# A change to a kernel

A Trainium2 kernel in raw Bass. Each change is traced through the code before it is run; then its result is given, and at the end why.

## The inputs

From the reference program:

~~~python
D_MODEL = 1024
BATCH = 1
SEQ = 512
DEPTH = 1
DEC_BATCH = 1
DEC_SEQ = 32
PAST_LEN = 1024
CHUNK = 64
N_META = 16
CONV_CH = 512
CONV_WIDTH = 31
SB_HEADS = 8
SB_HEAD_DIM = 64
SB_WIDTH = SB_HEADS * SB_HEAD_DIM
MIX_WIDTH = CONV_CH + SB_WIDTH
IN_WIDTH = 2 * CONV_CH + 3 * SB_WIDTH
Q_BLOCK = 128
N_GROUPS = 4
EXPERTS_PER_GROUP = 8
N_EXPERTS = N_GROUPS * EXPERTS_PER_GROUP
TOP_K = 2
D_EXPERT = 256
EPS = 1e-6
kernel_name = 'hymba_conformer_stickbreak_hmoe_stream'
_drawn_inputs = setup_inputs
def setup_inputs(seed: int = 0) -> dict:
    key = jax.random.key(seed)
    ks = jax.random.split(key, 24)
    f32 = jnp.float32
    nrm = lambda k, shape, s: jax.random.normal(k, shape, f32) * s
    return {
        'x_prompt': nrm(ks[0], (BATCH, SEQ, D_MODEL), 1.0),
        'x_sample': nrm(ks[1], (DEC_BATCH, DEC_SEQ, D_MODEL), 1.0),
        'cache_k': nrm(ks[2], (DEPTH, DEC_BATCH, PAST_LEN, SB_HEADS, SB_HEAD_DIM), 1.0),
        'cache_v': nrm(ks[3], (DEPTH, DEC_BATCH, PAST_LEN, SB_HEADS, SB_HEAD_DIM), 1.0),
        'cache_conv': nrm(ks[4], (DEPTH, DEC_BATCH, CONV_WIDTH - 1, CONV_CH), 0.5),
        'meta_tokens': nrm(ks[5], (N_META, D_MODEL), 1.0),
        'g_mix': 1.0 + nrm(ks[6], (DEPTH, D_MODEL), 0.02),
        'w_in': nrm(ks[7], (DEPTH, D_MODEL, IN_WIDTH), D_MODEL ** -0.5),
        'conv_w': nrm(ks[8], (DEPTH, CONV_WIDTH, CONV_CH), CONV_WIDTH ** -0.5),
        'conv_b': nrm(ks[9], (DEPTH, CONV_CH), 0.02),
        'conv_ln_g': 1.0 + nrm(ks[10], (DEPTH, CONV_CH), 0.02),
        'conv_ln_b': nrm(ks[11], (DEPTH, CONV_CH), 0.02),
        'g_sb': 1.0 + nrm(ks[12], (DEPTH, SB_WIDTH), 0.02),
        'w_out': nrm(ks[13], (DEPTH, MIX_WIDTH, D_MODEL), MIX_WIDTH ** -0.5),
        'g_ffn': 1.0 + nrm(ks[14], (DEPTH, D_MODEL), 0.02),
        'w_router_group': nrm(ks[15], (DEPTH, D_MODEL, N_GROUPS), D_MODEL ** -0.5),
        'b_router_group': nrm(ks[16], (DEPTH, N_GROUPS), 0.01),
        'w_router_expert': nrm(ks[17], (DEPTH, D_MODEL, N_EXPERTS), D_MODEL ** -0.5),
        'b_router_expert': nrm(ks[18], (DEPTH, N_EXPERTS), 0.01),
        'w_expert_in': nrm(ks[19], (DEPTH, N_EXPERTS, D_MODEL, 2 * D_EXPERT), D_MODEL ** -0.5),
        'w_expert_out': nrm(ks[20], (DEPTH, N_EXPERTS, D_EXPERT, D_MODEL), D_EXPERT ** -0.5),
        'g_final': 1.0 + nrm(ks[21], (D_MODEL,), 0.02),
    }
def setup_inputs(seed=0):
    import zlib
    import numpy as np
    out = dict(_drawn_inputs(seed))
    spreads = {}
    factors = {'conv_ln_b': 3.663,
     'g_ffn': 2.726,
     'b_router_group': 8.0,
     'b_router_expert': 4.091,
     'g_final': 2.749}
    for name, (base, spread) in spreads.items():
        noise = np.random.default_rng([zlib.crc32(name.encode()), seed]).standard_normal(out[name].shape)
        drawn = base * np.exp(spread * noise) if base else spread * noise
        out[name] = __import__('jax').numpy.asarray(drawn.astype(out[name].dtype))
    for name, factor in factors.items():
        out[name] = (out[name] * factor).astype(out[name].dtype)
    return out
~~~

## The kernel

This version passes the check below. Parts that the changes do not touch are left out, as marked.

~~~python
from contextlib import ExitStack
import concourse.bass as bass
from concourse import mybir
ALU = mybir.AluOpType
ACT = mybir.ActivationFunctionType
AX = mybir.AxisListType
F32 = mybir.dt.float32
F32R = mybir.dt.float32r
BF16 = mybir.dt.bfloat16
I32 = mybir.dt.int32
U32 = mybir.dt.uint32
P = 128
D = 1024
KD = D // P
CC = 512
NI = CC // P
HEADS, HD = 8, 64
# ... lines 18 to 22 left out
ROWS = [P, P, P, P, COLS - 4 * P]
NC = len(ROWS)
TAPS = 31
HIST = TAPS - 1
UW = HIST + TP + HIST + TS
US = HIST + TP
EPS = 1e-6
NEG = -1.0e30
ZCLAMP = 30.0
NG, EPG, NE, FE = 4, 8, 32, 256
TILE = 64
NTILE = COLS // TILE
# ... lines 35 to 46 stand in the diff
MORE_TURNED, MORE_XT, MORE_GU, MORE_SIL, MORE_ACT, MORE_ACT_TURNED, MORE_ACT_T, MORE_ROWS, MORE_SCALED = range(1, 10)
MORE = MORE_SCALED
def build(nc, x_prompt, x_sample, cache_k, cache_v, cache_conv, meta, g_mix, w_in, conv_w, conv_b,
          ln_g, ln_b, g_sb, w_out, g_ffn, w_rg, b_rg, w_re, b_re, w_ei, w_eo, g_fin,
          y_p, y_s, nk_p, nv_p, ncv_p, nk_s, nv_s, ncv_s):
    with ExitStack() as ctx:
        def sb(name, shape, dt=F32):
            return ctx.enter_context(nc.sbuf_tensor(name, shape, dt))
        def sem(name):
            return ctx.enter_context(nc.semaphore(name))
# ... lines 57 to 64 left out
        cw = sb("cw", [P, 8192])
# ... lines 66 to 84 left out
        stat = sb("stat", [P, 48])
# ... lines 86 to 92 left out
        ckt = cw[:, 0:4096].rearrange("p (i s) -> p i s", i=NI)
        cv = cw[:, 4096:8192].rearrange("p (b c) -> p b c", b=8)
        wout = cw[:, :].rearrange("p (k n) -> p k n", k=8)
# ... lines 96 to 131 left out
        wi = [t[:, 0:4096].rearrange("p (k n) -> p k n", k=KD) for t in slots]
        wo = [t[:, 4096:6144].rearrange("p (k n) -> p k n", k=2) for t in slots]
        xg = [cw[:, 1024 * b:1024 * b + 1024] for b in range(3)]
        yg = [cw[:, 3072 + 1024 * b:4096 + 1024 * b] for b in range(3)]
        rest = lowf[:, 12288:14256]
        xt = [t.rearrange("p (k t) -> p k t", k=KD) for t in (cw[:, 6144:7168], cw[:, 7168:8192], rest[:, 0:1024])]
# ... lines 138 to 140 left out
        tab = rest[:, 1536:1536 + 4 * PAIRS].rearrange("p (g f) -> p g f", f=4)
# ... lines 142 to 145 left out
        fill = cw[:, 0:576]
        def late(lo, n):
            return cw[:, 3072 + lo:3072 + lo + n]
# ... lines 149 to 180 left out
        y0 = [part(1024 * c, 1024) for c in range(NC)]
        y1 = [part(5120 + 1024 * c, 1024) for c in range(NC)]
        yo = [part(10240 + 1024 * c, 1024) for c in range(NC)]
        gfn = part(15360, 1024)
# ... lines 185 to 188 left out
        x_loaded = [sem(f"x_loaded{c}") for c in range(NC)]
        vec_loaded = sem("vec_loaded")
        convw_loaded = sem("convw_loaded")
        hist_loaded = sem("hist_loaded")
        win_loaded = [sem(f"win_loaded{s}") for s in range(WSLOTS)]
        wv_loaded = [sem(f"wv_loaded{q}") for q in range(4)]
        ck_loaded = sem("ck_loaded")
        cv_loaded = sem("cv_loaded")
        wout_loaded = sem("wout_loaded")
# ... lines 198 to 203 stand in the diff
        var_ready = sem("var_ready")
        rstd_ready = sem("rstd_ready")
        ssq_ready = sem("ssq_ready")
        h_ready = sem("h_ready")
        h_turned = sem("h_turned")
        ht_ready = sem("ht_ready")
        small_turned = sem("small_turned")
        small_ready = sem("small_ready")
# ... lines 212 to 252 left out
        res_done = sem("res_done")
# ... lines 254 to 275 left out
        zero_ready = sem("zero_ready")
# ... lines 277 to 284 left out
        gu_done = sem("gu_done")
# ... lines 286 to 292 left out
        more_free = sem("more_free")
        more_loaded = sem("more_loaded")
        more_idx = sem("more_idx")
        more_gathered = sem("more_gathered")
        more_chain = sem("more_chain")
        more_scattered = sem("more_scattered")
        experts_done = sem("experts_done")
        y_loaded = [sem(f"y_loaded{c}") for c in range(NC)]
        gfn_loaded = sem("gfn_loaded")
# ... lines 302 to 315 stand in the diff
        for unit, (q0, p0, blocks) in enumerate([(S0, 32, 9), (512, 0, 5)]):
            for n in range(blocks):
                own = n == 0
                b = blocks - 1 - n
                st = dict(unit=unit, n=HEADS * 32, first=own, last=n == blocks - 1,
                          rows=(p0, p0 + 32) if own else (0, P), q0=q0, p0=p0, b=b, own=own)
                few.append(st)
        for h in range(HEADS):
            for b in range(3, -1, -1):
# ... lines 325 to 341 left out
        sums = [sum(not st["last"] for st in steps[:s + 1]) for s in range(NS)]
        unit_bank = lambda unit: 6 + unit if unit < 2 else 4 + unit % 2
        block = ctx.enter_context(nc.Block())
        def pair_loop(eng, step, tail=0):
            for g in range(RING):
                step(g, g, 0)
            rounds = (PAIRS - tail) // RING
            with eng.Fori(1, rounds) as n:
                for s in range(RING):
                    step(n * RING + s, s, n)
            for g in range(rounds * RING, PAIRS):
                step(g, g % RING, g // RING)
        def peeled(g):
            return isinstance(g, int)
        def by_partition(t, k):
            return t.rearrange("p (q k) -> p k q", k=k)
        def each_further_tile(eng, tile, before=lambda: None):
            eng.wait_ge(ent_ready, 1)
            most = eng.value_load(cnt[0:1, NE:NE + 1], min_val=0, max_val=COLS)
            with eng.If(most > TILE):
# ... lines 362 to 364 left out
                with eng.Fori(0, NE) as e:
                    tokens = eng.value_load(cnt[0:1, bass.ds(e, 1)], min_val=0, max_val=COLS)
                    with eng.If(tokens > TILE):
                        tiles = eng.snap((tokens + (TILE - 1)) // TILE, min_val=2, max_val=NTILE)
                        with eng.Fori(1, tiles) as t:
# ... lines 370 to 372 left out
        def _(sp):
# ... lines 374 to 438 left out
            def load_wi(g, s, half):
                q = 2 * s + half
                if not peeled(g) or g >= RING:
                    sp.wait_ge(gu_done, g - RING + 1)
                e = bass.ds(g * 2 + half, 1)
                sp.dma_start(wi[q], w_ei[0, e].rearrange("a (p k) n -> p (a k) n", p=P)).then_inc(wi_loaded[q], 16)
            def load_wo(g, s):
                if not peeled(g) or g >= RING:
                    sp.wait_ge(y_done, g - RING + 1)
                for half in range(2):
                    q = 2 * s + half
                    e = bass.ds(g * 2 + half, 1)
                    sp.dma_start(wo[q], w_eo[0, e].rearrange("a (p k) n -> p (a k) n", p=P)).then_inc(wo_loaded[q], 16)
            load_wi(0, 0, 0)
            load_wi(0, 0, 1)
            for c in range(NC):
                if c == 4:
                    sp.wait_ge(res_done, NC)
# ... lines 457 to 459 left out
                if c == 0:
                    load_wo(0, 0)
                elif c < 3:
                    load_wi(1, 1, c - 1)
                elif c == 3:
                    load_wo(1, 1)
            sp.wait_ge(logit_done, NC)
            sp.wait_ge(h2_stored[0], 16 * 3)
            sp.wait_ge(gathered[0], 16)
            load_wi(2, 2, 1)
            sp.wait_ge(h2_stored[1], 16 * 2)
            sp.wait_ge(tab_ready, 2)
            load_wo(2, 2)
            def step(g, s):
                load_wi(g, s, 0)
                load_wi(g, s, 1)
# ... lines 476 to 486 stand in the diff
                sp.wait_ge(more_free, n + 1)
                sp.dma_start(more_tab, tab_dram[bass.ds(t * (TILE * NE), TILE * NE), :].rearrange(
                    "(s m) f -> s m f", m=NE)[:, bass.ds((e % 2) * PAIRS + e // 2, 1), :].rearrange(
                    "s m f -> s (m f)")).then_inc(more_loaded, 16)
                sp.dma_start(wi[0], w_ei[0, bass.ds(e, 1)].rearrange("a (p k) n -> p (a k) n", p=P)).then_inc(more_loaded, 16)
                sp.dma_start(wo[0], w_eo[0, bass.ds(e, 1)].rearrange("a (p k) n -> p (a k) n", p=P)).then_inc(more_loaded, 16)
            each_further_tile(sp, more)
            sp.wait_ge(experts_done, 1)
            for c in range(NC):
                for k, dst in enumerate((y0[c], y1[c])):
                    lo = k * COLS + P * c
                    if c < 4:
                        sp.dma_start(dst, y_dram[lo:lo + P, :]).then_inc(y_loaded[c], 16)
                    else:
# ... lines 501 to 510 stand in the diff
                    sp.dma_start(y_p[0, P * c - META:P * c + P - META], yo[c]).then_inc(yo_stored, 16)
                else:
                    sp.dma_start(y_p[0, SEQ - META:SEQ], yo[c][0:16, :]).then_inc(yo_stored, 16)
                    sp.dma_start(y_s[0], yo[c][32:64, :]).then_inc(yo_stored, 16)
            sp.wait_ge(yo_stored, 16 * 6)
        @block.gpsimd
        def _(pool):
            done = [0]
# ... lines 519 to 545 left out
            def root(t):
                roots[0] += 1
                pool.wait_ge(var_ready, roots[0])
                pool.tensor_tensor(t, t, nhalf[0:t.shape[0], :].broadcast_to(list(t.shape)), ALU.pow).then_inc(rstd_ready, 1)
            for c in range(NC):
                root(stat[0:ROWS[c], 24 + c:25 + c])
# ... lines 552 to 572 left out
            for s, st in enumerate(steps):
# ... lines 574 to 576 left out
                if 1 <= i < NI:
# ... lines 578 to 580 left out
                    pool.tensor_tensor(lnt, yc[:, 0, :] if i == 1 else lnt, yc[:, i, :], ALU.add).then_inc(ln_summed, 1)
                i = s - LN_STEP - 3
                if 1 <= i < NI:
# ... lines 584 to 586 left out
                    pool.tensor_tensor(lnr, lnsq[:, 0, :] if i == 1 else lnr, lnsq[:, i, :], ALU.add).then_inc(ln_summed, 1)
# ... lines 588 to 592 left out
                if "h" in st:
# ... lines 594 to 597 left out
                    else:
                        pool.wait_ge(cs_ready, sums[st["before"]["s"]])
                        pool.tensor_copy(new[:, c0:c0 + P], el[s % 3][:, 0:P])
                        pool.tensor_tensor(new[:, c0 + P:512], old[:, c0 + P:512], el[s % 3][:, P:n],
                                           ALU.add).then_inc(cs_ready, 1)
# ... lines 603 to 607 left out
                else:
                    pool.wait_ge(el_ready, s + 1)
                    pool.wait_ge(cs_ready, sums[st["before"]["s"]])
                    pool.tensor_tensor(new[:, 0:n], old[:, 0:n], el[s % 3][:, 0:n], ALU.add).then_inc(cs_ready, 1)
            root(stat_o[:, 0:4 * HEADS])
            root(stat_o[0:64, 4 * HEADS:5 * HEADS])
            pool.wait_ge(res_done, 1)
            def iota(out, pattern, base=0, by_partition=0):
                pool.iota(out, pattern, base=base, channel_multiplier=by_partition,
                          allow_small_or_imprecise_dtypes=True).then_inc(zero_ready, 1)
            iota(io32, [[1, NE]])
            iota(colid, [[P, NC]], by_partition=1)
            iota(fall4, [[-1, NG]], base=NG)
            iota(iotile, [[32, 2], [1, 8], [8, 4]])
            iota(ecol, [[1, PAIRS], [PAIRS, 2]])
            pool.memset(lg[:, 4, :], 0.0).then_inc(zero_ready, 1)
# ... lines 624 to 635 stand in the diff
            pool.wait_ge(zero_ready, EARLY_CONST + 3)
            def gather(g, s):
                if not peeled(g) or g >= RING:
                    pool.wait_ge(xg_turned, g - RING + 1)
                pool.tensor_copy(idx[s], tab[:, bass.ds(g, 1), 0:1].rearrange("p a f -> p (a f)")).then_inc(idx_ready, 1)
                pool.wait_ge(idx_ready, g + 1)
                pool.sem_inc(pool_passed, 1)
                pool.indirect_dma_start(
                    out=xg[s], out_offset=None, in_=h2_dram,
                    in_offset=bass.IndirectOffsetOnAxis(ap=idx[s].bitcast(U32), axis=0),
                    bounds_check=COLS - 1, oob_is_err=False).then_inc(gathered[s], 16)
            def gates(g, s):
                if not peeled(g) or g >= RING:
                    pool.wait_ge(yg_ready, g - RING + 1)
                if peeled(g) and g == 0:
                    pool.wait_ge(tab_ready, 2)
                pool.tensor_copy(gat[s], tab[:, bass.ds(g, 1), 2:3].rearrange("p a f -> p (a f)")).then_inc(gat_ready, 1)
            def scatter(g, s, n):
                if not peeled(g) or g >= RING:
# ... lines 655 to 663 left out
            def step(g, s, n):
# ... lines 665 to 673 left out
            for g in range(LAG, 3 * RING):
                step(g, g % RING, g // RING)
            with pool.Fori(3, PAIRS // RING) as n:
                for s in range(RING):
                    step(n * RING + s, s, n)
            for g in range(PAIRS // RING * RING, PAIRS):
                step(g, g % RING, g // RING)
            for g in range(PAIRS - LAG, PAIRS):
                if g + RING < PAIRS:
                    gates(g + RING, g % RING)
                scatter(g, g % RING, g // RING)
            for b in range(3):
                pool.wait_ge(scattered[b], 16 * len(range(b, PAIRS, 3)))
# ... lines 687 to 705 left out
            def table():
# ... lines 707 to 710 left out
                for k in range(2):
                    for c in range(NC):
                        w = ROWS[c]
                        pool.indirect_dma_start(
                            out=tab_dram, out_offset=bass.IndirectOffsetOnAxis(ap=adr[k][0:w, c:c + 1].bitcast(U32), axis=0),
                            in_=ent[k][0:w, c, :], in_offset=None, bounds_check=COLS * NE - 1,
                            oob_is_err=False).then_inc(tab_stored, 16)
                pool.wait_ge(tab_stored, 16 * 2 * NC)
# ... lines 719 to 738 stand in the diff
            pe.wait_ge(vec_loaded, 16 * 5)
            pe.transpose(ps[:, 7, 0:24], vecrow[0:24, :], ident[0:24, 0:24]).then_inc(small_turned, 1)
            def turn_input(c):
                w = ROWS[c]
                pe.wait_ge(h_ready, c + 1)
                if c >= 2:
                    pe.wait_ge(ht_ready, c - 1)
                pt = ps[:, 2 * (c % 2):2 * (c % 2) + 2, :].rearrange("p b (k t) -> p (b k) t", t=P)
# ... lines 747 to 784 left out
            for j in range(16):
# ... lines 786 to 793 left out
                for half in range(2):
                    cols = slice(HALF * half, HALF * half + HALF)
                    for k in range(KD):
                        for m, (w, h) in enumerate(((w_hi[j % HSLOTS], ht_hi), (w_hi[j % HSLOTS], ht_lo), (w_lo[j % WSLOTS], ht_hi))):
                            mm = pe.matmul(ps[:, 2 * (j % 2) + half, 0:HALF], w[:, k, :],
# ... lines 799 to 879 left out
            def mean():
                pe.wait_ge(o_ready, max(ended[0], ended[1]))
                pe.wait_ge(ln_summed, NI - 1)
                for half in range(2):
                    mm = pe.matmul(ps[:, 6 + half, 0:HALF], nones[:, :], lnt[:, HALF * half:HALF * half + HALF],
                                   start=True, stop=True)
                mm.then_inc(mean_done, 1)
            def variance():
                pe.wait_ge(ln_summed, 2 * (NI - 1))
                for half in range(2):
                    mm = pe.matmul(ps[:, 6 + half, 0:HALF], nones[:, :], lnr[:, HALF * half:HALF * half + HALF],
# ... lines 891 to 923 left out
            def project(c, ks, ns=range(2)):
                w = ROWS[c]
                if w < P:
                    for k in ks:
# ... lines 928 to 931 left out
                    mm.then_inc(res_done, 1)
                    return
                for n in ns:
                    for k in ks:
# ... lines 936 to 938 left out
                if ks.stop == KD and ns.stop == 2:
                    mm.then_inc(res_done, 1)
# ... lines 941 to 990 left out
            def table(c):
# ... lines 992 to 996 left out
                for half in range(2):
                    for k in range(2):
                        mm = pe.matmul(ps[TILE * half:TILE * half + TILE, 6, 0:2 * PAIRS], place[c][0:w, k, :],
                                       entry[c][0:w, k].rearrange("p f (g h) -> p h f g", h=2)[:, half],
# ... lines 1001 to 1003 left out
            def gate_table():
                pe.wait_ge(gentry_ready, NC)
                for c in range(NC):
                    w = ROWS[c]
                    for half in range(2):
                        for k in range(2):
                            mm = pe.matmul(ps[TILE * half:TILE * half + TILE, 7, 0:PAIRS], place[c][0:w, k, :],
                                           gentry[c][0:w, k].rearrange("p (g h) -> p h g", h=2)[:, half],
# ... lines 1012 to 1051 left out
            def turn(g, s, n):
                pe.wait_ge(gathered[s], n * 16 + 16)
                if not peeled(g) or g >= 1:
                    pe.wait_ge(xt_ready, g)
                for k in range(KD):
                    mm = pe.transpose(ps[:, k // 4, P * (k % 4):P * (k % 4) + P], xg[s][:, P * k:P * k + P], ident[:, :])
                mm.then_inc(xg_turned, 1)
            def gate_up(g, s, n):
                for half in range(2):
                    pe.wait_ge(wi_loaded[2 * s + half], n * 16 + 16)
                pe.wait_ge(xt_ready, g + 1)
                if peeled(g) and g == 2:
                    pe.wait_ge(tab_ready, 2)
# ... lines 1065 to 1070 stand in the diff
                                       start=k == 0, stop=k == KD - 1, skip_group_check=True)
                mm.then_inc(gu_done, 1)
            def turn_act(g):
                pe.wait_ge(act_ready, g + 1)
                if not peeled(g) or g >= 1:
                    pe.wait_ge(act_t_ready, g)
                for k in range(2):
                    mm = pe.transpose(ps[:, 6, P * k:P * k + P], gact[:, P * k:P * k + P], ident[:, :])
                mm.then_inc(act_turned, 1)
            def down(g, s, n):
                for half in range(2):
                    pe.wait_ge(wo_loaded[2 * s + half], n * 16 + 16)
                pe.wait_ge(act_t_ready, g + 1)
                if not peeled(g) or g >= 1:
# ... lines 1085 to 1087 left out
                for m in range(2):
                    for k in range(2):
                        for half in range(2):
                            mm = pe.matmul(ps[TILE * half:TILE * half + TILE, 4 + m, :],
                                           gact_t[:, k, TILE * half:TILE * half + TILE],
                                           wo[2 * s + half][:, k, 512 * m:512 * m + 512], start=k == 0, stop=k == 1,
                                           skip_group_check=True)
                mm.then_inc(y_done, 1)
            def step(g, s, n):
                gate_up(g, s, n)
                if not (peeled(g) and g == PAIRS - 1):
                    turn(g + 1, (s + 1) % RING, n if s + 1 < RING else n + 1)
# ... lines 1100 to 1106 stand in the diff
                for k in range(KD):
                    mm = pe.transpose(ps[:, k // 4, P * (k % 4):P * (k % 4) + TILE], xg[0][0:TILE, P * k:P * k + P],
                                      ident[0:TILE, 0:TILE])
                mm.then_inc(more_chain, 1)
                pe.wait_ge(more_chain, n * MORE + MORE_XT)
                pe.sem_inc(pe_passed, 1)
                for k in range(KD):
                    mm = pe.matmul(ps[0:TILE, 2, :], xt[0][:, k, 0:TILE], wi[0][:, k, :],
                                   start=k == 0, stop=k == KD - 1)
# ... lines 1116 to 1131 left out
        def _(act):
            def square_sum(out, src, acc):
                return act.activation(out, src, ACT.Square, accum_out=acc)
            def sumsq_input(c):
# ... lines 1136 to 1139 left out
                square_sum(sq1[0:w, :], x[0:w, c, :], stat[0:w, c:c + 1]).then_inc(ssq_ready, 1)
# ... lines 1141 to 1174 left out
            for i in range(NI):
                act.wait_ge(proj_done, 9 + 2 * i)
                act.activation(kt[:, i, :].rearrange("p (a t) -> p a t", a=2), ps[:, 0:2, 0:HALF], ACT.Copy).then_inc(qk_done, 1)
# ... lines 1178 to 1180 left out
                act.activation(qt[:, i, :].rearrange("p (a t) -> p a t", a=2), ps[:, 2:4, 0:HALF], ACT.Copy,
                               scale=HD ** -0.5).then_inc(qk_done, 1)
# ... lines 1183 to 1195 left out
            for s in range(NS + 2):
# ... lines 1197 to 1206 left out
                if s == LN_STEP + 11:
# ... lines 1208 to 1210 left out
                    act.activation(lnr, lnr, ACT.Exp, scale=-0.5).then_inc(lnr_done, 1)
# ... lines 1212 to 1216 left out
            for i in range(NI):
                act.wait_ge(norm_ready, i + 1)
                act.activation(mixt[:, i, :], yc[:, i, :], ACT.Silu, bias=vt[:, 16 + i:17 + i],
                               scale=vt[:, 12 + i:13 + i]).then_inc(mixa_ready, 1)
# ... lines 1221 to 1234 left out
            def sumsq_x2(c):
# ... lines 1236 to 1239 left out
                if w == P:
                    square_sum(sq2[0:w, :], x[0:w, c, :], stat[0:w, 8 + c:9 + c]).then_inc(ssq2_ready, 1)
                    return
                square_sum(sq2[0:w, 0:512], x[0:w, c, 0:512], stat[0:w, 8 + c:9 + c]).then_inc(ssq2_ready, 1)
                act.wait_ge(x2_ready, NC + 1)
                square_sum(sq2[0:w, 512:1024], x[0:w, c, 512:1024], stat[0:w, 45:46]).then_inc(ssq2_ready, 1)
# ... lines 1246 to 1260 left out
            def silu(g, s):
                act.wait_ge(gu_done, g + 1)
                if not peeled(g) or g >= 1:
# ... lines 1264 to 1266 left out
            def gated_rows(g, s, n):
                act.wait_ge(y_done, g + 1)
                act.wait_ge(gat_ready, g + 1)
                if not peeled(g) or g >= RING:
                    act.wait_ge(scattered[s], n * 16)
                act.activation(yg[s].rearrange("p (m n) -> p m n", m=2), ps[:, 4:6, :],
                               ACT.Copy, scale=gat[s]).then_inc(yg_ready, 1)
            def step(g, s, n):
                silu(g, s)
                gated_rows(g, s, n)
            pair_loop(act, step, tail=1)
            def more(n, e, t):
                act.wait_ge(more_chain, n * MORE + MORE_GU)
                act.activation(gact[0:TILE, :].rearrange("p (k q) -> p k q", k=2), by_partition(ps[0:TILE, 2, 0:FE], 2),
                               ACT.Silu).then_inc(more_chain, 1)
                act.wait_ge(more_chain, n * MORE + MORE_ROWS)
                act.activation(yg[0][0:TILE].rearrange("p (m n) -> p m n", m=2), ps[0:TILE, 4:6, :], ACT.Copy,
                               scale=more_tab[:, 2:3]).then_inc(more_chain, 1)
            each_further_tile(act, more)
            for c in range(NC):
                w = ROWS[c]
                act.wait_ge(sum_ready, c + 1)
# ... lines 1289 to 1297 stand in the diff
            rooted = [0]
            def halves(t):
                return t.rearrange("p (a t) -> p a t", a=2)
            def link(ins):
                chain[0] += 1
                ins.then_inc(dve_chain, 1)
                dve.wait_ge(dve_chain, chain[0])
            def rstd(dst, src, scale):
                dve.tensor_scalar(dst, src, scale, EPS, ALU.mult, ALU.add).then_inc(var_ready, 1)
                rooted[0] += 1
                dve.wait_ge(rstd_ready, rooted[0])
            def scale_input(c):
                w = ROWS[c]
                dve.wait_ge(ssq_ready, c + 1)
                rstd(stat[0:w, 24 + c:25 + c], stat[0:w, c:c + 1], 1.0 / D)
                if c >= 2:
                    dve.wait_ge(h_turned, c - 1)
                dve.tensor_scalar(h1[c % 2][0:w, :], x[0:w, c, :], stat[0:w, 24 + c:25 + c], None,
# ... lines 1316 to 1329 left out
            for c in range(NC):
                cols = slice(P * c, P * c + ROWS[c])
                dve.wait_ge(ht_ready, c + 1)
                dve.tensor_copy(ht_hi[:, :, cols], ht[:, :, cols]).then_inc(ht_hi_ready, 1)
            for c in range(NC):
                cols = slice(P * c, P * c + ROWS[c])
# ... lines 1336 to 1338 left out
            def tap(i, j):
                if j == 0:
                    link(dve.tensor_scalar(conv[:, i, :], u[:, i, 0:CW], cwt[:, i, 0:1], None, ALU.mult))
                else:
                    link(dve.scalar_tensor_tensor(conv[:, i, :], u[:, i, j:j + CW], cwt[:, i, j:j + 1],
                                                  conv[:, i, :], ALU.mult, ALU.add))
                if j == TAPS - 1:
                    for dst, src in ((yc[:, i, 0:TP], conv[:, i, 0:TP]), (yc[:, i, S0:COLS], conv[:, i, US:US + TS])):
                        dve.tensor_scalar(dst, src, vt[:, 8 + i:9 + i], None, ALU.add).then_inc(yc_ready, 1)
# ... lines 1348 to 1360 left out
            def deviation(i):
# ... lines 1362 to 1364 left out
                dve.scalar_tensor_tensor(halves(yc[:, i, :]), ps[:, 6:8, 0:HALF], 1.0 / CC,
                                         halves(yc[:, i, :]), ALU.mult, ALU.add).then_inc(dev_ready, 1)
            def variances():
                dve.wait_ge(var_done, 1)
                dve.tensor_scalar(halves(lnv), ps[:, 6:8, 0:HALF], -1.0 / CC, EPS, ALU.mult, ALU.add).then_inc(lnv_ready, 1)
            def refine(j):
# ... lines 1371 to 1376 left out
                elif j == 2:
                    link(dve.tensor_scalar(lnt, lnt, -0.5, 1.5, ALU.mult, ALU.add))
# ... lines 1379 to 1432 left out
            for lo, w, cc in ((0, P, slice(0, 4)), (0, 64, slice(4, 5))):
# ... lines 1434 to 1436 left out
                link(dve.tensor_reduce(st8, osq[0:w, cc, :].rearrange("p c (h d) -> p (c h) d", d=HD), AX.X, ALU.add))
# ... lines 1438 to 1455 left out
            def residual(c):
                w = ROWS[c]
                dve.wait_ge(res_done, c + 1)
                if w == P:
                    dve.tensor_tensor(x[0:w, c, :].rearrange("p (a n) -> p a n", a=2), x[0:w, c, :].rearrange("p (a n) -> p a n", a=2),
                                      ps[0:w, 4 + 2 * (c % 2):6 + 2 * (c % 2), :], ALU.add).then_inc(x2_ready, 1)
                else:
                    for n in range(2):
                        cols = slice(512 * n, 512 * n + 512)
                        dve.tensor_tensor(x[0:w, c, cols], x[0:w, c, cols], ps[w * n:w * n + w, 4 + n, :], ALU.add).then_inc(x2_ready, 1)
            def normed_h2(c):
# ... lines 1467 to 1471 left out
                def times_gain(ks):
                    return dve.tensor_tensor(h.rearrange("p (k q) -> p k q", k=KD)[:, ks], by_partition(x[0:w, c, :], KD)[:, ks],
                                             by_partition(gff[0:w, :], KD)[:, ks], ALU.mult)
                dve.wait_ge(x2_ready, c + 1 if w == P else NC + 1)
                link(times_gain(slice(0, KD // 2)))
                dve.wait_ge(ssq2_ready, c + 1)
                if w == P:
                    dve.tensor_scalar(stat[0:w, 32 + c:33 + c], stat[0:w, 8 + c:9 + c], 1.0 / D, EPS, ALU.mult, ALU.add).then_inc(var_ready, 1)
                else:
                    link(dve.tensor_scalar(stat[0:w, 8 + c:9 + c], stat[0:w, 8 + c:9 + c], 1.0 / D, EPS, ALU.mult, ALU.add))
                    dve.wait_ge(ssq2_ready, c + 2)
                    dve.scalar_tensor_tensor(stat[0:w, 32 + c:33 + c], stat[0:w, 45:46], 1.0 / D, stat[0:w, 8 + c:9 + c],
                                             ALU.mult, ALU.add).then_inc(var_ready, 1)
                link(times_gain(slice(KD // 2, KD)))
                rooted[0] += 1
                dve.wait_ge(rstd_ready, rooted[0])
                dve.tensor_scalar(h, h, stat[0:w, 32 + c:33 + c], None, ALU.mult).then_inc(h2_ready, 1)
            def choose(c):
                w = ROWS[c]
                lgg, lge = lg[0:w, c, 0:NG], lg[0:w, c, NG:NG + NE]
                dve.wait_ge(logit_done, c + 1)
                link(dve.tensor_tensor(lg[0:w, c, :], ps[0:w, 2 + c % 2, 0:36], bias36[0:w, :], ALU.add))
                link(dve.tensor_reduce(gmax[0:w, c:c + 1], lgg, AX.X, ALU.max))
                link(dve.scalar_tensor_tensor(gscore[0:w], lgg, gmax[0:w, c:c + 1], fall4[0:w], ALU.is_equal, ALU.mult))
                link(dve.tensor_reduce(gfirst[0:w], gscore[0:w], AX.X, ALU.max))
                link(dve.tensor_scalar(gother[0:w], gscore[0:w], gfirst[0:w], 1.0, ALU.is_equal, ALU.subtract))
                le3 = lge.rearrange("p (g e) -> p g e", g=NG)
                link(dve.scalar_tensor_tensor(le3, gother[0:w].unsqueeze(2).broadcast_to([w, NG, EPG]), -NEG, le3,
                                              ALU.mult, ALU.add))
                link(dve.max(top8[0:w, c, :], lge))
                link(dve.max_index(at8[0:w, :], top8[0:w, c, :], lge))
                link(dve.tensor_scalar(picked[0:w, :], at8[0:w, 0:2], beyond[0:w, c:c + 1], None, ALU.add))
                link(dve.tensor_tensor(pick[c][0:w], io32[0:w].unsqueeze(1).broadcast_to([w, 2, NE]),
                                       picked[0:w].unsqueeze(2).broadcast_to([w, 2, NE]), ALU.is_equal))
                dve.tensor_tensor(mb[0:w, NE * c:NE * c + NE], pick[c][0:w, 0, :], pick[c][0:w, 1, :], ALU.add).then_inc(picks_ready, 1)
            def place_at(c):
# ... lines 1508 to 1510 left out
                if c < 2:
                    for k in range(2):
                        link(dve.tensor_tensor(few32[0:w], pos, pick[c][0:w, k, :], ALU.mult))
                        ins = dve.tensor_reduce(at[0:w, c, k:k + 1], few32[0:w], AX.X, ALU.add)
                        if k == 0:
                            link(ins)
                else:
                    t = tmp[0:w, 0:2 * NE].rearrange("p (k e) -> p k e", k=2)
                    link(dve.tensor_tensor(t, pos.unsqueeze(1).broadcast_to([w, 2, NE]), pick[c][0:w], ALU.mult))
                    ins = dve.tensor_reduce(at[0:w, c, :], t, AX.X, ALU.add)
                ins.then_inc(at_ready, 1)
                dve.wait_ge(at_ready, c + 1)
            def places(c):
                w = ROWS[c]
                dve.tensor_tensor(place[c][0:w], iotile[0:w].unsqueeze(1).broadcast_to([w, 2, TILE]),
                                  at[0:w, c, :].unsqueeze(2).broadcast_to([w, 2, TILE]), ALU.is_equal).then_inc(places_ready, 1)
            def entries(c):
                w = ROWS[c]
                dve.tensor_tensor(entry[c][0:w], pick[c][0:w].unsqueeze(2).broadcast_to([w, 2, 2, NE]),
                                  low2[0:w, c].unsqueeze(3).broadcast_to([w, 2, 2, NE]), ALU.mult).then_inc(entries_ready, 1)
            dve.wait_ge(router_loaded, 16 * 5)
            residual(0)
            dve.wait_ge(zero_ready, EARLY_CONST)
            link(dve.tensor_scalar(beyond, colid, float(TP), BIGF, ALU.is_ge, ALU.mult))
            link(dve.scalar_tensor_tensor(beyond, colid, float(S0), beyond, ALU.is_lt, ALU.mult))
            link(dve.tensor_scalar(low2.rearrange("p c k f -> p c (k f)"), wide(colid, 4), -BIGF, None, ALU.add))
            link(dve.tensor_scalar(low2[:, :, 1, 1], low2[:, :, 1, 1], float(COLS), None, ALU.add))
            normed_h2(0)
            residual(1)
            normed_h2(1)
            residual(2)
            normed_h2(2)
            choose(0)
            choose(1)
            place_at(0)
            residual(3)
            place_at(1)
            normed_h2(3)
# ... lines 1549 to 1560 stand in the diff
            entries(4)
            place_at(4)
            places(4)
            dve.tensor_tensor(c3(gex), lg[:, :, 0:NG], wide(gmax, NG), ALU.subtract).then_inc(gsub_ready, 1)
            m1, m2 = top8[:, :, 0], top8[:, :, 1]
            gsum, esum, t0, e2, pg, p1, p2 = (sm[:, 5 * k:5 * k + 5] for k in range(7))
            g12 = sm[:, 40:40 + 2 * NC].rearrange("p (c k) -> p c k", c=NC)
            dve.tensor_tensor(e2, m2, m1, ALU.subtract).then_inc(gsub_ready, 1)
            dve.tensor_tensor(c3(ex), lg[:, :, NG:NG + NE], m1.unsqueeze(2).broadcast_to([P, NC, NE]), ALU.subtract).then_inc(gsub_ready, 1)
            dve.wait_ge(tab_summed, 1)
            sums2 = ps[:, 6, 0:2 * PAIRS].rearrange("p (f g) -> p g f", f=2)
            dve.tensor_scalar(tab[:, :, 0:2], sums2, BIGF, None, ALU.add).then_inc(tab_ready, 1)
            dve.wait_ge(gexp_ready, 2)
            link(dve.tensor_reduce(gsum, c3(gex), AX.X, ALU.add))
            link(dve.reciprocal(pg, gsum))
            dve.wait_ge(eexp_ready, 1)
            link(dve.tensor_reduce(esum, c3(ex), AX.X, ALU.add))
            link(dve.reciprocal(p1, esum))
            link(dve.tensor_tensor(p2, e2, p1, ALU.mult))
            link(dve.tensor_tensor(t0, p1, p2, ALU.add))
# ... lines 1581 to 1588 left out
            def further_tiles():
                dve.wait_ge(zero_ready, EARLY_CONST + 3)
                for k in range(2):
                    link(dve.tensor_copy(ent[k][:, :, 0], colid))
                    link(dve.tensor_scalar(ent[k][:, :, 1], colid, float(COLS * k), None, ALU.add))
# ... lines 1594 to 1598 left out
                link(dve.tensor_reduce(ad, t5, AX.X, ALU.add))
                link(dve.scalar_tensor_tensor(ad, at, float(NE), ad, ALU.mult, ALU.add))
                for k in range(2):
                    link(dve.tensor_tensor(adr[k], ad[:, :, k], beyond, ALU.add))
# ... lines 1603 to 1606 left out
            def gates_in():
                dve.wait_ge(gates_summed, 1)
                dve.tensor_copy(tab[:, :, 2:3], ps[:, 7, 0:PAIRS].unsqueeze(2)).then_inc(tab_ready, 1)
            def copy_xt(g, s):
                dve.wait_ge(xg_turned, g + 1)
                if not peeled(g) or g >= RING:
                    dve.wait_ge(gu_done, g - RING + 1)
# ... lines 1614 to 1618 left out
            def copy_act_t(g):
                dve.wait_ge(act_turned, g + 1)
                if not peeled(g) or g >= 1:
                    dve.wait_ge(y_done, g)
                dve.tensor_copy(gact_t, ps[:, 6, 0:2 * P].rearrange("p (k t) -> p k t", k=2)).then_inc(act_t_ready, 1)
            def step(g, s, n):
                gate_times_up(g, s)
                copy_act_t(g)
                if not (peeled(g) and g == PAIRS - 1):
# ... lines 1628 to 1631 left out
            pair_loop(dve, step, tail=1)
            def more(n, e, t):
                dve.wait_ge(more_chain, n * MORE + MORE_TURNED)
                dve.tensor_copy(xt[0][:, :, 0:TILE], ps[:, 0:2, :].rearrange("p b (k t) -> p (b k) t", t=P)[:, :, 0:TILE]).then_inc(more_chain, 1)
                dve.wait_ge(more_chain, n * MORE + MORE_SIL)
                ga = gact[0:TILE, :].rearrange("p (k q) -> p k q", k=2)
                dve.tensor_tensor(ga, ga, by_partition(ps[0:TILE, 2, FE:2 * FE], 2), ALU.mult).then_inc(more_chain, 1)
                dve.wait_ge(more_chain, n * MORE + MORE_ACT_TURNED)
                dve.tensor_copy(gact_t[:, :, 0:TILE], ps[:, 6, 0:2 * P].rearrange("p (k t) -> p k t", k=2)[:, :, 0:TILE]).then_inc(more_chain, 1)
# ... lines 1641 to 1651 stand in the diff
                dve.wait_ge(ssq3_ready, c + 1)
                dve.tensor_scalar(stat[0:w, 40 + c:41 + c], stat[0:w, 16 + c:17 + c], 1.0 / D, EPS, ALU.mult, ALU.add).then_inc(var_ready, 1)
# ... lines 1654 to 1661 stand in the diff
            dve.wait_ge(gfn_loaded, 16)
            before = rooted[0]
            add_experts(0)
            for c in range(NC):
                if c + 1 < NC:
                    add_experts(c + 1)
                mean_square(c)
                if c >= 1:
                    norm_out(c - 1)
# ... lines 1671 to 1692 left out
~~~

## The check

Each version is built for the chip and then run in the instruction-level simulator with its race detector on. The run must end, and the outputs must be finite and agree with the reference within bounds. A version can fail by a data race, a semaphore race, a deadlock, NaN or inf, wrong values, a read of memory that it has not written, or a refusal by the build. The simulator fills memory that was never written with NaN and refuses most reads of bytes that still belong to an earlier tile. The race detector takes semaphore waits and drains, with what follows from them, as order. Queue order serves between TensorE's matmuls and transposes, except in the row-tile case below; on another engine it does not order a compute instruction's write after an earlier compute instruction's read, whatever the distance. It also counts as data races, when nothing orders them, two engines on one PSUM bank and 32-partition quadrant, reads included; two matmuls from different row tiles of one tiling mode into one bank and quadrant; and two Pool instructions in which different Q7 cores both read or both write the same 16 partitions, the cores being counted from each operand's start partition. A wait on an engine's compute instruction covers its earlier compute instructions. Most reads of SBUF or PSUM bytes last written under another tensor's name are refused, padding included.

## Change 1, to the kernel above

~~~diff
--- before.py
+++ after.py
@@ -35,12 +35,11 @@
 BIGF = 65536.0
 PAIRS = NE // 2
 RING = 3
+HALVED = 2
 TAPS_EARLY = (13, 13, 13, 50)
 TAPS_STEP = 2
 LN_STEP = 24
 LAG = 5
-POOL_ADDS = ()
-POOL_NORMS = ()
 WSLOTS = 6
 WARM = 12
 HSLOTS = 3
@@ -198,6 +197,8 @@
         router_loaded = sem("router_loaded")
         wi_loaded = [sem(f"wi_loaded{q}") for q in range(2 * RING)]
         wo_loaded = [sem(f"wo_loaded{q}") for q in range(2 * RING)]
+        wi_rest_loaded = {2 * (g % RING) + half: sem(f"wi_rest_loaded{2 * (g % RING) + half}")
+                          for g in range(PAIRS - HALVED, PAIRS) for half in range(2)}
         const_ready = sem("const_ready")
         pool_chain = sem("pool_chain")
         dve_chain = sem("dve_chain")
@@ -302,14 +303,10 @@
         sum_ready = sem("sum_ready")
         ssq3_ready = sem("ssq3_ready")
         yo_ready = sem("yo_ready")
-        yo2_ready = sem("yo2_ready")
-        scaled = sem("scaled")
         yo_stored = sem("yo_stored")
-        y01_ready = sem("y01_ready")
         lnl_done = sem("lnl_done")
         lnr_done = sem("lnr_done")
         lnv_ready = sem("lnv_ready")
-        ROOTS_BEFORE = NC + 2 + NC
         N_CONST = 16
         EARLY_CONST = 9
         few, many = [], []
@@ -476,11 +473,18 @@
                 load_wo(g, s)
             for g in range(RING, 2 * RING):
                 step(g, g % RING)
-            with sp.Fori(2, PAIRS // RING) as n:
+            with sp.Fori(2, PAIRS // RING - 1) as n:
                 for s in range(RING):
                     step(n * RING + s, s)
-            for g in range(PAIRS // RING * RING, PAIRS):
+            for g in range((PAIRS // RING - 1) * RING, PAIRS - HALVED):
                 step(g, g % RING)
+            for g in range(PAIRS - HALVED, PAIRS):
+                sp.wait_ge(gu_done, g - RING + 1)
+                for ks, landed in ((slice(0, KD // 2), wi_loaded), (slice(KD // 2, KD), wi_rest_loaded)):
+                    for half in range(2):
+                        q = 2 * (g % RING) + half
+                        sp.dma_start(wi[q][:, ks], w_ei[0, 2 * g + half].rearrange("(p k) n -> p k n", p=P)[:, ks]).then_inc(landed[q], 16)
+                load_wo(g, g % RING)
             sp.wait_ge(y_done, PAIRS - 2)
             sp.dma_start(gfn, g_fin.rearrange("(a d) -> a d", a=1).broadcast_to([P, D])).then_inc(gfn_loaded, 16)
             def more(n, e, t):
@@ -501,10 +505,7 @@
                         sp.dma_start(dst[0:16, :], y_dram[lo:lo + 16, :]).then_inc(y_loaded[c], 16)
                         sp.dma_start(dst[32:64, :], y_dram[lo + 32:lo + 64, :]).then_inc(y_loaded[c], 16)
             for c in range(NC):
-                if c in POOL_NORMS:
-                    sp.wait_ge(yo2_ready, POOL_NORMS.index(c) + 1)
-                else:
-                    sp.wait_ge(yo_ready, c + 1 - sum(q < c for q in POOL_NORMS))
+                sp.wait_ge(yo_ready, c + 1)
                 if c == 0:
                     sp.dma_start(y_p[0, 0:P - META], yo[c][META:P, :]).then_inc(yo_stored, 16)
                 elif c < 4:
@@ -624,12 +625,13 @@
             pool.memset(top8[:, 4, :], 0.0).then_inc(zero_ready, 1)
             pool.memset(pick[4], 0.0).then_inc(zero_ready, 1)
             pool.memset(early(258, NC + 2 * NC), 0.0).then_inc(zero_ready, 1)
-            for c in range(NC):
-                root(stat[0:ROWS[c], 32 + c:33 + c])
-            pool.wait_ge(res_done, NC)
-            pool.memset(cw[:, 0:3072], 0.0).then_inc(zero_ready, 1)
             pool.memset(ent[0], 0.0).then_inc(zero_ready, 1)
             pool.memset(ent[1], 0.0).then_inc(zero_ready, 1)
+            for c in range(NC):
+                if c == 4:
+                    pool.wait_ge(res_done, NC)
+                    pool.memset(cw[:, 0:3072], 0.0).then_inc(zero_ready, 1)
+                root(stat[0:ROWS[c], 32 + c:33 + c])
             pool.wait_ge(tab_ready, 1)
             pool.wait_ge(h2_stored[0], 16 * 3)
             pool.wait_ge(h2_stored[1], 16 * 2)
@@ -719,20 +721,8 @@
                 pool.sem_inc(more_free, 1)
             each_further_tile(pool, more, table)
             pool.sem_inc(experts_done, 1)
-            def scale_out(c):
-                pool.wait_ge(scaled, POOL_NORMS.index(c) + 1)
-                pool.wait_ge(gfn_loaded, 16)
-                pool.tensor_tensor(yo[c], yo[c], gfn, ALU.mult).then_inc(yo2_ready, 1)
-            for c in range(NC):
-                w = ROWS[c]
-                if c in POOL_ADDS:
-                    pool.wait_ge(y_loaded[c], 32)
-                    pool.tensor_tensor(y0[c][0:w, :], y0[c][0:w, :], y1[c][0:w, :], ALU.add).then_inc(y01_ready, 1)
-                if c >= 1:
-                    root(stat[0:ROWS[c - 1], 39 + c:40 + c])
-                if c - 2 in POOL_NORMS:
-                    scale_out(c - 2)
-            root(stat[0:ROWS[4], 44:45])
+            for c in range(NC):
+                root(stat[0:ROWS[c], 40 + c:41 + c])
         @block.tensor
         def _(pe):
             pe.wait_ge(const_ready, N_CONST)
@@ -1065,6 +1055,9 @@
                 if not peeled(g) or g >= RING:
                     pe.wait_ge(act_ready, g - RING + 1)
                 for k in range(KD):
+                    if peeled(g) and g >= PAIRS - HALVED and k == KD // 2:
+                        for half in range(2):
+                            pe.wait_ge(wi_rest_loaded[2 * s + half], 16)
                     for half in range(2):
                         mm = pe.matmul(ps[TILE * half:TILE * half + TILE, GU_BANK[s], :],
                                        xt[s][:, k, TILE * half:TILE * half + TILE], wi[2 * s + half][:, k, :],
@@ -1100,7 +1093,7 @@
                 turn_act(g)
                 down(g, s, n)
             turn(0, 0, 0)
-            pair_loop(pe, step, tail=1)
+            pair_loop(pe, step, tail=4)
             def more(n, e, t):
                 pe.wait_ge(more_gathered, n * 16 + 16)
                 pe.sem_inc(pe_passed, 1)
@@ -1289,9 +1282,6 @@
                 if c >= 1:
                     act.wait_ge(ssq3_ready, c)
                 square_sum(sq3[0:w, :], x[0:w, c, :], stat[0:w, 16 + c:17 + c]).then_inc(ssq3_ready, 1)
-                if c - 1 in POOL_NORMS:
-                    act.wait_ge(rstd_ready, ROOTS_BEFORE + c)
-                    act.activation(yo[c - 1], x[:, c - 1, :], ACT.Copy, scale=stat[:, 39 + c:40 + c]).then_inc(scaled, 1)
         @block.vector
         def _(dve):
             chain = [0]
@@ -1549,12 +1539,14 @@
             choose(2)
             residual(4)
             normed_h2(4)
+            choose(3)
             place_at(2)
-            for c in range(3):
+            for c in range(2):
                 places(c)
                 entries(c)
-            choose(3)
             choose(4)
+            places(2)
+            entries(2)
             place_at(3)
             places(3)
             entries(3)
@@ -1641,11 +1633,8 @@
             each_further_tile(dve, more)
             def add_experts(c):
                 w = ROWS[c]
-                if c in POOL_ADDS:
-                    dve.wait_ge(y01_ready, POOL_ADDS.index(c) + 1)
-                else:
-                    dve.wait_ge(y_loaded[c], 32 if c < 4 else 64)
-                    link(dve.tensor_tensor(y0[c][0:w, :], y0[c][0:w, :], y1[c][0:w, :], ALU.add))
+                dve.wait_ge(y_loaded[c], 32 if c < 4 else 64)
+                link(dve.tensor_tensor(y0[c][0:w, :], y0[c][0:w, :], y1[c][0:w, :], ALU.add))
                 dve.tensor_tensor(x[0:w, c, :], x[0:w, c, :], y0[c][0:w, :], ALU.add).then_inc(sum_ready, 1)
             def mean_square(c):
                 w = ROWS[c]
@@ -1654,8 +1643,6 @@
                 rooted[0] += 1
             def norm_out(c):
                 w = ROWS[c]
-                if c in POOL_NORMS:
-                    return
                 dve.wait_ge(rstd_ready, before + c + 1)
                 dve.scalar_tensor_tensor(yo[c][0:w, :], x[0:w, c, :], stat[0:w, 40 + c:41 + c], gfn[0:w, :],
                                          ALU.mult, ALU.mult).then_inc(yo_ready, 1)
~~~

### Trace

1. Hunks in order.
 - Constants: `HALVED = 2` added, `POOL_ADDS`/`POOL_NORMS` removed.
 - Semaphores: four `wi_rest_loaded` added. `yo2_ready`, `scaled`, `y01_ready` and `ROOTS_BEFORE` removed.
 - SP: `Fori(2, PAIRS // RING - 1)`; pairs 14 and 15 load `wi` in two k-halves; the output wait becomes `yo_ready >= c + 1`.
 - Pool: `ent` memsets move before the second-norm roots; the `cw[:, 0:3072]` memset moves before root 4; the last roots are rewritten.
 - PE: `gate_up` gains a wait at `k == 4`; the pair loop gets `tail=4`.
 - ACT: the `POOL_NORMS` branch goes.
 - DVE: `choose(3)` moves before `place_at(2)`, `places(2)`/`entries(2)` move after `choose(4)`; the `POOL_*` branches go.

2. Removed names. Both tuples were empty, so `if c in POOL_ADDS`, `if c in POOL_NORMS` and `if c - 1 in POOL_NORMS` never ran. Every printed wait on `yo2_ready`, `scaled` and `y01_ready` goes with its increment. The old SP wait reduced to `yo_ready >= c + 1 - 0`, the same value as now. The old tail roots were c=1..4 on columns 40..43 with `ROWS[c-1]`, then column 44 with `ROWS[4]`; the new loop gives columns 40..44 with `ROWS[c]`. The five roots are identical.

3. SP loop cover. PAIRS=16, RING=3. `load_wi(0..2)` come first, then 3..5, `Fori(2, 4)` gives 6..11, the Python loop `range(12, 14)` gives 12 and 13, and the new loop 14 and 15. Each pair is loaded once.

4. Do the new semaphores match their users? Pair 14 has slot 2, so keys 4 and 5; pair 15 has slot 0, so keys 0 and 1. The dict holds {4, 5, 0, 1}, all distinct. Each receives one DMA increment of 16, and PE waits for 16. For `wi_loaded[4]` the loads are g = 2, 5, 8, 11, 14, so the first half at g=14 brings it to 80; PE waits `n * 16 + 16` with n=4, which is 80. For `wi_loaded[0]` the loads are 0, 3, 6, 9, 12, 15, giving 96 against n=5. The two half-loads in flight use different semaphores, as the Trainium skill's DMA page advises for transfers whose partial completions could otherwise fill one count. No ambiguous count arises.

5. Are the half operands right? `wi[q][:, ks]` is [128, 4, 512]. `w_ei[0, 2 * g + half]` is [1024, 512], viewed as `p k n` with k=8 and cut by the same `ks`. The row map is the full load's `(p k)`, and dim 0 still carries the partitions. Each partition's source run is 4·512·4 = 8192 bytes, contiguous. Both halves of `k` are written before their readers: k=0..3 under `wi_loaded`, k=4..7 under `wi_rest_loaded`.

6. May the slot be overwritten? `sp.wait_ge(gu_done, g - RING + 1)` is 12 for g=14, so pair 11, the last user of slot 2, is finished; it is 13 for g=15, so pair 12 is finished. `load_wo` follows with its own `y_done` wait. SP waits only on pairs three back, and PE for pair 14 needs only loads that then issue. No cycle.

7. PE loop. With `tail=4`, rounds = 12 // 3 = 4: peeled 0..2, `Fori(1, 4)` gives 3..11, then peeled 12..15 with n = 4, 4, 4, 5. Pairs 14 and 15 are therefore Python integers and meet the new `if`; with `tail=1`, pair 14 would have been inside the loop. At g=14, s=2, `turn(15, 0, 5)` waits `gathered[0] >= 96`, the sixth gather into slot 0. At g=15 the turn is skipped. DVE and ACT keep `tail=1`, but their semaphore numbers go by g, so differing unrolling does not matter.

8. Does the mid-group wait upset PSUM? It sits between k=3 and k=4 of the two groups in `GU_BANK[s]`. The halves write partitions 0:64 and 64:128, hence different quadrants. Each starts once at k=0, and the PSUM page ties clearing to the quadrants written. ACT reads only after `gu_done`, which comes from the last matmul. Waiting alters no accumulation bits.

9. `zero_ready`. Five iotas, then `lg`, `top8`, `pick[4]` and `early` give 9 = `EARLY_CONST`. Increments 10 and 11 are now the `ent` memsets, 12 the `cw` memset. The printed waits are 9 in DVE before `beyond`, and 12 before the gathers and in `further_tiles`. Both keep their meaning, and all increments come from Pool. A left-out wait for exactly 10 would be the only kind affected; none is printed.

10. Is the `cw` memset early? `wout` covers all of `cw` and is read by `project`. The memset still follows `pool.wait_ge(res_done, NC)`, and the fifth increment comes from the last projection. It writes columns 0:3072 only; `late` and `yg` begin at 3072. Gathers into `xg` come after `zero_ready >= 12`.

11. Does Pool's wait close a circle? Roots 0..3 come first, so `normed_h2(3)` can end before it. `res_done` 5 needs the fifth projection, which `residual(4)` also needs, and `residual(4)` precedes `normed_h2(4)` and its root on DVE. Root 4 could never run before `res_done` 5. No cycle follows.

12. Are the `ent` bytes free? Their placement is left out. Formerly the memsets followed `res_done` NC; now only `res_done` 1 and the attention roots precede them. `ent` is read by Pool's `table()` after the pair loop, so it cannot lie in `late` or other `cw` space that `xg`, `yg` and `xt` rewrite; the region holding `wout` is thereby excluded. Another tenant still being read cannot be excluded by the printed lines. The early memsets at the same point show that such freed space exists.

13. DVE reorder, data. `choose(3)` waits `logit_done >= 4`, and its bank is 3. Its scratch (`gscore`, `gother`, `at8`, `picked`) is chained by `link`, and only the last write to `mb` is left open, on its own columns. `place_at(2)` reads `pick[2]`, linked in `choose(2)`. `places(2)` needs `at[:, 2, :]`, completed by `dve.wait_ge(at_ready, c + 1)`. `places_ready` and `entries_ready` still count 0, 1, 2, 3, 4 in order.

14. Can PE now write a position bank that DVE reads? `picks_ready` 4 now comes before `place_at(2)`, so PE's rank product for chunk 3 may overlap that read. The same distance already existed: `choose(1)` precedes `place_at(0)`, and formerly `choose(4)` preceded `place_at(3)`. So chunk c+1 running against chunk c had to be guarded for those cases, by alternate banks or a wait. `choose(4)` still follows `place_at(2)`, so the distance never reaches two. The bank itself is left out.

15. Could the reorder deadlock? `choose(3)` now needs logits 3 before `at_ready` 3, and `choose(4)` needs logits 4 before `entries_ready` 3. A cycle would need PE to put a wait for `place_at(2)` before logits 3, or `table(2)` before logits 4. PE's call order is left out. Logits depend on `h2`, produced by `normed_h2(3)` and `normed_h2(4)`, both earlier on DVE, so no printed line requires such an order.

16. Weighing. The halved loads, the unrolling, the counts and the memset order all close on printed lines. What remains is possible, not shown: PE's hidden order against the new DVE order (deadlock), then the hidden `ent` placement (race). The riskiest new access, the k=4..7 read of `wi`, is closed by `pe.wait_ge(wi_rest_loaded[2 * s + half], 16)` reached through `tail=4`. The forecast is a pass.

Verdict before the run: it passes the check (chance of passing: 80 in 100).

### Result

The version passed the check. It also gave the right result on a Trainium2 chip.

## Why change 1 passed

A near version failed with a semaphore race:

~~~text
SemaphoreRace: PE (I-3482) waits for semaphore $126 wi_loaded4 >= 80, which can be met by SP (I-300) (incremented it to 80) and also by SP (I-302) (incremented it to 96): on hardware the wait may pass after either.
~~~

From that version to this one (the hunks that bear on the fault; 7 others are left out):

~~~diff
--- before.py
+++ after.py
@@ -200,4 +198,6 @@
         wi_loaded = [sem(f"wi_loaded{q}") for q in range(2 * RING)]
         wo_loaded = [sem(f"wo_loaded{q}") for q in range(2 * RING)]
+        wi_rest_loaded = {2 * (g % RING) + half: sem(f"wi_rest_loaded{2 * (g % RING) + half}")
+                          for g in range(PAIRS - HALVED, PAIRS) for half in range(2)}
         const_ready = sem("const_ready")
         pool_chain = sem("pool_chain")
@@ -485,8 +481,8 @@
             for g in range(PAIRS - HALVED, PAIRS):
                 sp.wait_ge(gu_done, g - RING + 1)
-                for ks in (slice(0, KD // 2), slice(KD // 2, KD)):
+                for ks, landed in ((slice(0, KD // 2), wi_loaded), (slice(KD // 2, KD), wi_rest_loaded)):
                     for half in range(2):
                         q = 2 * (g % RING) + half
-                        sp.dma_start(wi[q][:, ks], w_ei[0, 2 * g + half].rearrange("(p k) n -> p k n", p=P)[:, ks]).then_inc(wi_loaded[q], 16)
+                        sp.dma_start(wi[q][:, ks], w_ei[0, 2 * g + half].rearrange("(p k) n -> p k n", p=P)[:, ks]).then_inc(landed[q], 16)
                 load_wo(g, g % RING)
             sp.wait_ge(y_done, PAIRS - 2)
@@ -1077,5 +1058,5 @@
                     if peeled(g) and g >= PAIRS - HALVED and k == KD // 2:
                         for half in range(2):
-                            pe.wait_ge(wi_loaded[2 * s + half], n * 16 + 32)
+                            pe.wait_ge(wi_rest_loaded[2 * s + half], 16)
                     for half in range(2):
                         mm = pe.matmul(ps[TILE * half:TILE * half + TILE, GU_BANK[s], :],
~~~

The riskiest place is the split load of pairs 14 and 15. Each `wi[q]` slot now receives two DMAs, both issued after the single wait `sp.wait_ge(gu_done, g - RING + 1)`, so both can be in flight together.

The near version put both increments on `wi_loaded[q]`. For slot 4 the loads of pairs 2, 5, 8 and 11 bring 64, the first half of pair 14 brings 80 and the second 96. PE's wait `n * 16 + 16` with n = 4 is `wi_loaded4 >= 80`. The message names exactly this: it can be met by I-300 (to 80) and also by I-302 (to 96).

The deciding rule is the message's: a wait must not be one that an increment it did not count can also meet, unless that increment is ordered after the wait or after the increments that the wait counted. The Trainium skill's DMA page gives the chip's reason: a DMA's engines finish independently, so with two DMAs on one semaphore the later one's early engine increments can fill the earlier one's count.

Here `landed[q]` sends the second half to `wi_rest_loaded`, which gets one increment of 16 per entry, and PE waits for 16 before `k == KD // 2`. `tail=4` makes pairs 14 and 15 peeled, so the `if` is reached.

The trace in hindsight. Step 4 decided it: one load per semaphore in flight, counts 80 and 96 against n = 4 and 5, and 16 on each of the four new semaphores. Steps 3, 6 and 7 recount correctly.

One sentence of step 9 is false: a left-out wait for 10 is not the only kind that the new order affects. A wait for 11 formerly covered the `cw` memset and `ent[0]`, and now it covers only the two `ent` memsets. The printed waits are for 9 and 12, so the step's conclusion about them stands.

Step 12 left the placement of `ent` open, step 14 the PSUM bank of the rank product, and step 15 PE's call order; all three rest on left-out lines. The pass settles them for the simulator: no race and no deadlock was reported. The correct result on the chip agrees, though one right result does not prove the absence of a race there.

To carry over. When one DMA load is split into two that are in flight together, and the consumer waits for the parts separately, check that each part increments its own semaphore and that the consumer's wait for each part is actually emitted for those iterations.
